# A change to a kernel

A Trainium2 kernel in Tile. Each change is traced through the code before it is run; then its result is given, and at the end why.

## The inputs

From the reference program:

~~~python
D_MODEL = 1024
BATCH = 1
SEQ = 1024
DEPTH = 1
NSA_HEADS = 8
NSA_KV_GROUPS = 2
NSA_HEAD_DIM = 64
CMP_BLOCK = 32
CMP_STRIDE = 16
CMP_HIDDEN = 128
SEL_BLOCK = 64
SEL_TOPK = 8
WINDOW = 512
Q_BLOCK = 128
GLA_HEADS = 4
GLA_DK = 64
GLA_DV = 128
GLA_CHUNK = 64
GLA_LOWRANK = 16
GLA_TAU = 16.0
D_FF = 2816
EPS = 1e-6
NEG_INF = -1e30
FORCE = 1e9
NSA_Q_W = NSA_HEADS * NSA_HEAD_DIM
NSA_KV_W = NSA_KV_GROUPS * NSA_HEAD_DIM
GLA_K_W = GLA_HEADS * GLA_DK
GLA_V_W = GLA_HEADS * GLA_DV
D_MIX = NSA_Q_W + GLA_V_W
IN_SPLITS = (NSA_Q_W, NSA_KV_W, NSA_KV_W, NSA_KV_W, NSA_KV_W, NSA_KV_W, NSA_KV_W, NSA_HEADS * 3, GLA_K_W, GLA_K_W, GLA_V_W, GLA_V_W, GLA_LOWRANK)
D_IN_PROJ = sum(IN_SPLITS)
kernel_name = 'nsa_gla_macaron_hybrid'
_drawn_inputs = setup_inputs
def setup_inputs(seed: int = 0) -> dict:
    key = jax.random.key(seed)
    ks = jax.random.split(key, 24)
    f32 = jnp.float32
    def nrm(k, shape, scale):
        return jax.random.normal(k, shape, f32) * scale
    def gain(k, n):
        return 1.0 + 0.02 * jax.random.normal(k, (DEPTH, n), f32)
    L = DEPTH
    return {
        'x': nrm(ks[0], (BATCH, SEQ, D_MODEL), 1.0),
        'ffn1_norm': gain(ks[1], D_MODEL),
        'ffn1_w_gate': nrm(ks[2], (L, D_MODEL, D_FF), D_MODEL ** -0.5),
        'ffn1_w_up': nrm(ks[3], (L, D_MODEL, D_FF), D_MODEL ** -0.5),
        'ffn1_w_down': nrm(ks[4], (L, D_FF, D_MODEL), D_FF ** -0.5),
        'mix_norm': gain(ks[5], D_MODEL),
        'w_in': nrm(ks[6], (L, D_MODEL, D_IN_PROJ), D_MODEL ** -0.5),
        'nsa_pe_k': nrm(ks[7], (L, CMP_BLOCK, NSA_HEAD_DIM), 0.02),
        'nsa_w1_k': nrm(ks[8], (L, CMP_BLOCK * NSA_HEAD_DIM, CMP_HIDDEN), (CMP_BLOCK * NSA_HEAD_DIM) ** -0.5),
        'nsa_w2_k': nrm(ks[9], (L, CMP_HIDDEN, NSA_HEAD_DIM), CMP_HIDDEN ** -0.5),
        'nsa_pe_v': nrm(ks[10], (L, CMP_BLOCK, NSA_HEAD_DIM), 0.02),
        'nsa_w1_v': nrm(ks[11], (L, CMP_BLOCK * NSA_HEAD_DIM, CMP_HIDDEN), (CMP_BLOCK * NSA_HEAD_DIM) ** -0.5),
        'nsa_w2_v': nrm(ks[12], (L, CMP_HIDDEN, NSA_HEAD_DIM), CMP_HIDDEN ** -0.5),
        'gla_w_a2': nrm(ks[13], (L, GLA_LOWRANK, GLA_K_W), GLA_LOWRANK ** -0.5),
        'gla_b_a': nrm(ks[14], (L, GLA_K_W), 0.1),
        'gla_norm': gain(ks[15], GLA_DV),
        'w_out': nrm(ks[16], (L, D_MIX, D_MODEL), D_MIX ** -0.5),
        'ffn2_norm': gain(ks[17], D_MODEL),
        'ffn2_w_gate': nrm(ks[18], (L, D_MODEL, D_FF), D_MODEL ** -0.5),
        'ffn2_w_up': nrm(ks[19], (L, D_MODEL, D_FF), D_MODEL ** -0.5),
        'ffn2_w_down': nrm(ks[20], (L, D_FF, D_MODEL), D_FF ** -0.5),
        'final_norm': 1.0 + 0.02 * jax.random.normal(ks[21], (D_MODEL,), f32),
    }
def setup_inputs(seed=0):
    import zlib
    import numpy as np
    out = dict(_drawn_inputs(seed))
    spreads = {}
    factors = {'ffn1_norm': 5.148,
     'mix_norm': 3.223,
     'nsa_pe_k': 200.0,
     'nsa_pe_v': 200.0,
     'gla_b_a': 3.404,
     'gla_norm': 21.069,
     'ffn2_norm': 29.276,
     'final_norm': 20.714}
    for name, (base, spread) in spreads.items():
        noise = np.random.default_rng([zlib.crc32(name.encode()), seed]).standard_normal(out[name].shape)
        drawn = base * np.exp(spread * noise) if base else spread * noise
        out[name] = __import__('jax').numpy.asarray(drawn.astype(out[name].dtype))
    for name, factor in factors.items():
        out[name] = (out[name] * factor).astype(out[name].dtype)
    return out
~~~

## The kernel

This version passes the check below. Parts that the changes do not touch are left out, as marked.

~~~python
from contextlib import ExitStack
import concourse.bass as bass
import concourse.tile as tile
from concourse import mybir
F32 = mybir.dt.float32
R32 = mybir.dt.float32r
BF = mybir.dt.bfloat16
I32 = mybir.dt.int32
AF = mybir.ActivationFunctionType
OP = mybir.AluOpType
AX = mybir.AxisListType
PSUM = bass.MemoryType.PSUM
D = 1024
T = 1024
# ... lines 15 to 21 left out
SCR = (3, 0)
# ... lines 23 to 25 left out
PRE, APART, DELAY, QUAD, LA, LB, LC, LD, SD, SE, AHEAD, QM, PA, PB, Y1, Y2, TB, CD, CE, CF, YY, WF, NY = 2, 8, 8, 2, 1, 2, 2, 3, 0, 2, 3, 0, 6, 6, 3, 1, 3, 0, 0, 0, 8, 5, 0
# ... lines 27 to 30 left out
class Layer:
    def __init__(self, ctx, tc, ins, out, dbg):
# ... lines 33 to 42 left out
        self.nt = pool("nt", 2)
# ... lines 44 to 52 left out
    def tick(self, n=1):
        for _ in range(n):
# ... lines 55 to 59 left out
            elif self.side:
                self.turn = True
                try:
                    next(self.side[0])
                except StopIteration:
                    self.side.pop(0)
# ... lines 66 to 70 left out
    def weight(self, i):
# ... lines 72 to 74 left out
        if any(w is self.wtile[i] for w, _ in self.wrest):
# ... lines 76 to 87 left out
    def open_slots(self, n, kind, side="left"):
        stack = ExitStack()
        new = []
        for i in range(n):
            pool = stack.enter_context(self.tc.tile_pool(name=f"{kind}{len(self.stacks)}_{i}", bufs=1, side=side))
# ... lines 93 to 95 left out
    def close_slots(self):
        stack, old = self.stacks.pop()
# ... lines 98 to 102 left out
    def take(self, kinds, name, dt=R32, shape=(128, 2, 512)):
# ... lines 104 to 110 left out
        raise ValueError(f"no slot for {name}")
    def free(self, *tiles):
        for t in tiles:
            self.vacant.append(self.home.pop(id(t))[1])
    def home_of(self, t):
        return self.home.get(id(t))
    def pairs(self, j):
        if self.ring[j] is None:
            self.ring[j] = []
            for _ in range(2):
                s = next(s for s in self.vacant if s[1] == self.ringkind)
# ... lines 122 to 140 left out
    def split(self, hi, lo, src):
        self.nc.scalar.activation(hi, src, AF.Copy)
        self.nc.vector.tensor_tensor(lo, src, hi.bitcast(F32), OP.subtract)
# ... lines 144 to 156 left out
    def fetch(self, n=1):
        for _ in range(n):
# ... lines 159 to 167 left out
            for j in range(2):
                self.nc.scalar.activation(w[j][:, 0], self.wraw[i][:, j * 512:j * 512 + 512], AF.Copy)
# ... lines 170 to 177 left out
    def squares(self, st, x, ts, k, eng, first="acc"):
        nc = self.nc
        n = st["n"] = st.get("n", 0) + 1
        if n == 1 and "acc" in st:
            sq = st["acc"]
        elif n == 1 and first == "acc":
            sq = self.nt.tile([128, 512], F32, name="acc", bufs=1)
        else:
            sq = self.nt.tile([128, 512], F32, name=first if n == 1 else "sq")
        sq = sq[:, :ts.stop - ts.start]
        nc.scalar.activation(sq, x[:, k, ts], AF.Square)
        st.setdefault("sums", []).append(sq)
        if len(st["sums"]) > 2:
            acc, prev, _ = st["sums"]
            eng.tensor_tensor(acc, acc, prev, OP.add)
            del st["sums"][1]
    def total(self, st, eng):
        acc, last = st["sums"]
        eng.tensor_tensor(acc, acc, last, OP.add)
        st["sums"] = [acc]
    def rms(self, st, bank=3):
        nc = self.nc
        sums = st["sums"]
        nt = sums[0].shape[1] // 128
        ss = (self.one_bank(bank) if isinstance(bank, int) else bank[0])[:, :nt]
        for i, sq in enumerate(sums):
            for tt in range(nt):
                nc.tensor.matmul(ss[:, tt:tt + 1], sq[:, tt * 128:tt * 128 + 128], self.ones, start=(i == 0 and tt == 0),
                                 stop=(i == len(sums) - 1 and tt == nt - 1), skip_group_check=True)
        yield
        v = self.small.tile([128, 4], F32, name="v")[:, :nt]
        nc.vector.tensor_scalar(v, ss, 1.0 / D, EPS, op0=OP.mult, op1=OP.add)
        r = self.small.tile([128, 4], F32, name="r")
        nc.gpsimd.tensor_tensor(r[:, :nt], v, self.mhalf[:, :nt], OP.pow)
        yield
        yield
        st["rb"] = (self.one_bank(bank) if isinstance(bank, int) else bank[1])[:, :nt * 128]
        for tt in range(nt):
            nc.tensor.matmul(st["rb"][:, tt * 128:tt * 128 + 128], r[:, tt:tt + 1].to_broadcast([128, 128]),
                             self.ident, start=(tt == 0), stop=(tt == nt - 1), skip_group_check=True)
        yield
    def norm(self, st, x, h, which, half, bank=3, inplace=False, wait=0, pace=1):
# ... lines 220 to 222 left out
        for _ in range(1 + wait):
# ... lines 224 to 226 left out
    def normed(self, rb, x, h, which, half, inplace=False, pace=1):
# ... lines 228 to 230 left out
        for k in range(KT + 2):
            if k > 1:
                lows.pop(0)()
            if k < KT:
                hf = x[:, k, ts] if inplace else self.nt.tile([128, 512], F32, name="hf")
                nc.vector.scalar_tensor_tensor(hf, x[:, k, ts], self.gains[:, which, k:k + 1], rb,
                                               op0=OP.mult, op1=OP.mult)
                lows.append(self.halve(h[half][k], hf))
            for _ in range(int((k + 1) * pace) - int(k * pace)):
                yield
    def halve(self, t, src):
        self.nc.scalar.activation(t[:, 0], src, AF.Copy)
        return lambda: self.nc.vector.tensor_tensor(t[:, 1], src, t[:, 0].bitcast(F32), OP.subtract)
    def lift(self, x, h, which, half, k):
# ... lines 245 to 247 left out
        nc.scalar.activation(hi, xk, AF.Copy, scale=gain)
        nc.vector.scalar_tensor_tensor(h[half][k][:, 1], xk, gain, hi.bitcast(F32), op0=OP.mult, op1=OP.subtract)
    def combine(self, x, B, std, pace=1):
        nc = self.nc
        lo, hi = slice(0, 512), slice(512, T)
# ... lines 253 to 259 left out
        for k in range(4):
            minus(x[:, k, lo], x[:, k, hi], x[:, k, lo])
# ... lines 262 to 264 left out
            minus(x[:, k + 4, hi], x[:, k + 4, hi], x[:, k, lo])
            yield from step()
        lows = []
        for name, k0, ts in (("T2", 4, hi), ("T3", 0, hi), ("T1", 0, lo), ("T4", 4, lo)):
            while self.room("TA") < (5 if self.pos[0] >= 8 * std - 2 else 9):
                self.reserve = 4 * (self.pos[0] >= 8 * std)
                if lows:
                    lows.pop(0)()
                yield
            self.reserve = 0
            t = [self.take("TA", name) for _ in range(4)]
            for k in range(4):
                if name == "T4":
                    minus(x[:, 4 + k, lo], x[:, 4 + k, lo], x[:, 4 + k, hi])
                    yield from step()
                if len(lows) == 2:
                    lows.pop(0)()
# ... lines 282 to 284 left out
        while lows:
            lows.pop(0)()
            yield from step()
    def ffn(self, w, B, rb, std, late, load, raws, hooks):
        nc = self.nc
        S, V, G, W, X, Y, Z, Q, L = [], {}, [], {}, {}, {}, {}, {}, {}
# ... lines 291 to 295 left out
        def stock():
            if not S:
                S.extend(self.take("TA", "S", F32) for _ in range(2))
            return S
        def sums(f, what):
            g, u = raws[f]
            a11, a12, a21, a22 = g[:, :512], g[:, 512:], u[:, :512], u[:, 512:]
            if what:
                V[f] = [self.take("RTA", "v", F32) for _ in range(2)]
            (s1, s2), (s3, s4) = [[t[:, i] for i in range(2)] for t in V[f]]
            for o, p, q, op in ((s1, a21, a22, OP.add), (s2, s1, a11, OP.subtract), (s3, a11, a21, OP.subtract)) \
# ... lines 307 to 313 left out
        def ready(f, q, kinds):
# ... lines 315 to 320 left out
            nc.scalar.activation(t[:, 0], a, AF.Copy)
            def low():
# ... lines 323 to 325 left out
                if q == "A22":
                    self.free(raws.pop(f)[1])
# ... lines 328 to 334 left out
        def product(f, q, b, bank, first, last, post=None, keep=False):
            def mm():
                for _ in range(999):
# ... lines 338 to 346 left out
                if not keep:
                    self.free(W.pop((f, q)))
            seq.append(((f, q), lambda kinds: ready(f, q, kinds), mm, post))
        def extra():
            if not G:
                G.extend(self.take("TA", "g", F32) for _ in range(2))
# ... lines 353 to 357 left out
        def sums2(f, t0, t1):
            if f < HK:
                if f >= std:
                    send(bd[1][f], t0)
                t = self.nt.tile([128, 512], F32, name="sq")
# ... lines 363 to 366 left out
            k, l = f - HK, L.pop(f)
            t = self.nt.tile([128, 512], F32, name="sq")
# ... lines 369 to 378 left out
        def plain(f, half):
            def gate():
                z, u = Q.pop((f, half))
                scale = None if half else rb()
                t0 = L[f][:, 0] if half else extra()[1][:, f % 2]
                t = self.nt.tile([128, 512], F32, name="acc", bufs=1) if half else t0
                if scale is not None:
                    z, u, p = *[self.nt.tile([128, 512], F32, name=n) for n in ("hf", "sq")], (z, u)
# ... lines 387 to 390 left out
                nc.vector.scalar_tensor_tensor(t, t, 1.0, z, op0=OP.add, op1=OP.mult)
                nc.vector.tensor_tensor(t, t, u, OP.mult)
                if half:
                    sums2(f, t0, t)
                    self.free(L.pop(f))
# ... lines 396 to 405 left out
            for m in range(2):
                for i in range(2):
                    product(f, f"A{m + 1}{i + 1}", f"{kind}{i + 1}{half + 1}", lambda m=m: bank(m), i == 0, i == 1,
                            (lambda: todo.append([late if half == 0 else 1, gate])) if m and i else None, half == 0)
        def snap(dst, src):
            nc.scalar.activation(dst, src, AF.Copy)
        def strassen(f):
# ... lines 413 to 421 left out
            def p1():
                st["a"] = self.nt.tile([128, 512], F32, name="hf")
                snap(st["a"], X[f])
            def p2():
                a = st["a"]
                t = st["t"] = extra()[1][:, f % 2]
                nc.vector.tensor_tensor(a, Z.pop(f), a, OP.add)
                nc.scalar.activation(t, a, AF.Tanh, scale=0.5)
                todo.append([0, lambda: nc.vector.scalar_tensor_tensor(t, t, 1.0, a, op0=OP.add, op1=OP.mult)])
            def p6():
                snap(extra()[0][:, 0], X[f])
            def p5():
                snap(G[0][:, 1], X[f])
                todo.append([0, lambda: nc.vector.tensor_tensor(G[0][:, 1], Y[f], G[0][:, 1], OP.add)])
            def p3():
                z = X.pop(f)
                t = st["t1"] = self.nt.tile([128, 512], F32, name="acc", bufs=1)
                nc.scalar.activation(t, z, AF.Tanh, scale=0.5)
                def more():
                    nc.vector.scalar_tensor_tensor(t, t, 1.0, z, op0=OP.add, op1=OP.mult)
                    nc.vector.tensor_tensor(t, t, G[0][:, 1], OP.mult)
                todo.append([0, more])
            def p4():
                t = st["t"]
                nc.vector.tensor_tensor(G[0][:, 0], Y.pop(f), G[0][:, 0], OP.add)
# ... lines 447 to 473 left out
        def stream(room, n=99):
            while loads and n and self.room("TA") > room and (len(have) < AHEAD2 or not room):
                key, srcs = loads.pop(0)
# ... lines 477 to 484 left out
        def used(key):
            uses[key] -= 1
            if not uses[key]:
                self.free(have.pop(key))
        a2, b2, s2 = {}, {}, {}
        def hi_lo(src, kinds, name):
            t = self.take(kinds, name)
            nc.scalar.activation(t[:, 0], src, AF.Copy)
            return t, lambda: minus(t[:, 1], src, t[:, 0].bitcast(F32))
        def ready2(q, k, kinds):
# ... lines 495 to 512 left out
            if q == 5:
                m = need(("M", k))
                nc.vector.tensor_tensor(s, m[:, 0], m[:, 1], OP.add)
# ... lines 516 to 533 left out
        def second(q, k):
# ... lines 535 to 546 left out
            def done(ks):
                for k in ks:
                    self.free(a2.pop((q, k)), b2.pop((q, k)))
            def store(j, cs=slice(0, 512)):
                ot, tc = og * 4 + j, slice(ts.start + cs.start, ts.start + cs.stop)
                nc.vector.scalar_tensor_tensor(x_[0][:, ot, tc], banks[one][j][:, cs], 0.25, x_[0][:, ot, tc],
                                               op0=OP.mult, op1=OP.add)
# ... lines 554 to 609 left out
        def step(i=None):
            n = at_[0]
            key, make = seq[n][:2]
            if make and key not in made:
# ... lines 614 to 620 left out
                made.add(key)
# ... lines 622 to 629 left out
        def go():
            for i, (key, _, mm, post) in enumerate(seq):
# ... lines 632 to 642 left out
                if key[0] == FT - 1 and key[1] in gone:
                    self.free(*B.pop(gone[key[1]]))
# ... lines 645 to 679 left out
    def gates_and_decays(self, gsT, gT, gates, la, wa, w3):
        nc = self.nc
        nc.scalar.activation(w3, wa, AF.Copy)
# ... lines 683 to 687 left out
        nc.vector.tensor_scalar(gates, gates, 0.5, 0.5, op0=OP.mult, op1=OP.add)
# ... lines 689 to 710 left out
    def gla(self, h, qk, la, gv, wr, og_dram, one, work):
# ... lines 712 to 760 left out
        def scores2(i, A, kp):
# ... lines 762 to 764 left out
            nc.scalar.activation(kt, kp, AF.Copy)
# ... lines 766 to 773 left out
        def inter(i, c, o, eb, kv):
# ... lines 775 to 780 left out
            if i < 7 or c == 0:
                for pr in range(2):
                    nc.vector.scalar_tensor_tensor(S[1 - c][:, pr], S[c][:, pr],
                                                   eb[:, pr, c * 64 + 63:c * 64 + 64], kv[:, c, pr],
                                                   op0=OP.mult, op1=OP.add)
        def finish(i, o, sg):
            og = self.nt.tile([128, 512], F32, name="acc", bufs=1).rearrange("p (h t) -> p h t", h=4)
# ... lines 788 to 790 left out
            nc.vector.tensor_reduce(ss, og, AX.X, OP.add)
            nc.vector.tensor_scalar(ss, ss, 4.0 / 128, 4.0 * EPS, op0=OP.mult, op1=OP.add)
            nc.gpsimd.tensor_tensor(ss, ss, self.mhalf, OP.pow)
            og = self.nt.tile([128, 512], F32, name="sq").rearrange("p (h t) -> p h t", h=4)
# ... lines 795 to 825 left out
        for i in range(8):
# ... lines 827 to 853 left out
            nc.vector.scalar_tensor_tensor(sg, sg, 1.0, p4, op0=OP.add, op1=OP.mult)
# ... lines 855 to 864 left out
    def compress(self, X, Kc, Vc, one):
# ... lines 866 to 868 left out
        W = []
# ... lines 870 to 875 left out
        def product(b):
            w1, _, pe = W[b]
# ... lines 878 to 882 left out
        for b, (w1, w2, pe) in enumerate(W):
# ... lines 884 to 886 left out
            nc.vector.tensor_reduce(pb, m.rearrange("p j h -> p h j"), AX.X, OP.add)
# ... lines 888 to 897 left out
            nc.vector.tensor_scalar(z, z, p[:, 128:129], None, op0=OP.add)
            u = one.tile([128, 126], F32, name="u")
            nc.vector.tensor_tensor(u, z, z, OP.mult)
            nc.vector.tensor_scalar(u, u, 0.044715, 1.0, op0=OP.mult, op1=OP.add)
# ... lines 902 to 904 left out
            nc.vector.scalar_tensor_tensor(u, u, 1.0, z, op0=OP.add, op1=OP.mult)
# ... lines 906 to 908 left out
            if b == 0:
                nc.tensor.matmul(p2[:64, :126], w2, u, start=True, stop=True)
                for g in range(2):
                    nc.scalar.activation(Kc[g * 64:g * 64 + 64, g, :63], p2[:64, g * 63:g * 63 + 63], AF.Copy,
                                         scale=0.5)
            else:
# ... lines 915 to 917 left out
                nc.scalar.activation(c[:63], p2[:63, :128], AF.Copy, scale=0.5)
                for g in range(2):
                    cg = c[:63, g * 64:g * 64 + 64]
                    hi = one.tile([64, 64], R32, name="hi")
                    nc.scalar.activation(hi[:63], cg, AF.Copy)
# ... lines 923 to 925 left out
    def queries(self, w, q0, h, Qfd, Q1d, K2, masks, st, early, start):
# ... lines 927 to 934 left out
        for r, half in [(0, 0), (0, 1)] + [(r, half) for half in HF for r in (1, 2, 3)]:
            p = self.fm(w + r, 128, h, half, 2 if half == HF[0] else 1) if r else q0[half]
            q = early() if (r, half ^ HF[0]) in EQ else st.tile([128, 4, 2, 128], R32, name="q")
            qf = self.nt.tile([128, 512], F32, name="hf")
            nc.scalar.activation(qf, p, AF.Copy, scale=0.125)
# ... lines 940 to 944 left out
            nc.sync.dma_start(Q1d[bs, :, :, r].rearrange("b s p t -> p (b s) t"),
                              q.bitcast(F32).rearrange("p b s t -> p (b s) t"))
            if 0 < r < 3 and half == HF[1]:
                self.later(1)
    def keys(self, w, h, K1, K2, V):
        nc = self.nc
        for b in range(2):
            for half in range(2):
                ts = slice(half * 512, half * 512 + 512)
                p = self.fm(w + 4 + b, 128, h, half, 1)
                for g in range(2):
                    pg = p[g * 64:g * 64 + 64]
                    nc.scalar.activation(K1[b, g][:64, ts], pg, AF.Copy)
                    hi = K1[b, g][:64, ts].bitcast(F32)
                    nc.scalar.activation(K1[b, g][64:, ts], hi, AF.Copy)
                    nc.vector.tensor_tensor(K2[b, g][:64, ts], pg, hi, OP.subtract)
            self.later(1)
        def multiply(p, j, i, ks=range(KT)):
            self.tm(p[:, i], w + 6, 256, h, 2 * j + i, ks, first=(i == 0), last=(i == 1))
        def store(p, j):
            for i in range(2):
                nc.scalar.activation(V[:, 2 * j + i, :, :64], p[:, i], AF.Copy)
                nc.vector.tensor_tensor(V[:, 2 * j + i, :, 64:], p[:, i],
                                        V[:, 2 * j + i, :, :64].bitcast(F32), OP.subtract)
        for j in range(4):
            p = self.bank().rearrange("p (i v d) -> p i v d", i=2, v=4)
            multiply(p, j, 0)
            multiply(p, j, 1, range(KT if j < 3 else 4))
            if j < 3:
                store(p, j)
        return lambda: multiply(p, 3, 1, range(4, 8)), lambda: store(p, 3)
    def compressed(self, b, Q, masks, scr, small, bank, out, pcd, seld):
        nc = self.nc
        cm, idb, cs = masks
        many = lambda t: t[:, :, None].to_broadcast([128, 8, 64])
        word = lambda i, n: small[:, i:i + n]
        p = scr[:, :512].rearrange("p (h n) -> p h n", h=8)
        nm, den, gc = word(0, 8), word(8, 8), word(16, 8)
        s = bank().rearrange("p (h n) -> p h n", h=8)
        nc.tensor.matmul(s, self.ident_r, Q[:, 1].bitcast(R32), start=True, stop=False,
                         skip_group_check=True)
        for r in range(4):
            nc.tensor.matmul(s[:, 2 * r:2 * r + 2], Q[:, 0, r * 128:r * 128 + 128], self.Kc, start=False, stop=(r == 3),
                             skip_group_check=True)
            if r % 2:
                yield
        nc.gpsimd.tensor_copy(gc.rearrange("p (r g) -> p r g", g=2),
                              self.gates[:, b, :24].rearrange("p (g r c) -> p r g c", g=2, r=4)[:, :, :, 0])
        yield "read"
        nc.vector.tensor_reduce(nm, s, AX.X, OP.max)
        nc.vector.tensor_tensor(p, s, many(nm), OP.subtract)
        yield
        yield
        nc.scalar.activation(p, p, AF.Exp)
        yield
        yield
        nc.vector.tensor_reduce(den, p, AX.X, OP.add)
        nc.vector.reciprocal(den, den)
        if b == 0:
            nc.vector.tensor_scalar(den, den, cs[:, 128:129], None, op0=OP.mult)
        if b < 4:
            nc.vector.tensor_tensor(den, den, gc, OP.mult)
        yield
        (nc.vector if b < 4 else nc.gpsimd).tensor_tensor(p, p, many(den), OP.mult)
        yield
        yield
        if b >= 4:
            t = scr[:, 512:768].rearrange("p (r g n) -> p r g n", r=2, g=2)
            pr = p.rearrange("p (r g) n -> p r g n", g=2)
            nc.gpsimd.tensor_tensor(t, pr[:, :2], pr[:, 2:], OP.add)
            ip = scr[:, 768:896].rearrange("p (g s f) -> p g s f", g=2, f=4)
            nc.gpsimd.tensor_tensor(ip.rearrange("p g s f -> p g (s f)"), t[:, 0], t[:, 1], OP.add)
            nc.gpsimd.tensor_tensor(p, p, many(gc), OP.mult)
            yield
            yield
            keep = cs[:, 0:64].rearrange("p (b s) -> p b s", b=4)
            add = cs[:, 64:128].rearrange("p (b s) -> p b s", b=4)
            im = word(32, 32).rearrange("p (g s) -> p g s", g=2)
            nc.vector.tensor_reduce(im, ip, AX.X, OP.add)
            nc.vector.tensor_tensor(im[:, :, 1:], im[:, :, 1:], ip[:, :, :15, 3], OP.add)
# ... lines 1025 to 1031 stand in the diff
            nc.tensor.transpose(pT[:, r * 128:r * 128 + 128],
                                p[:, 2 * r:2 * r + 2].rearrange("p g n -> p (g n)"), self.ident)
        if b >= 4:
            tri = cm[:, 256:512].rearrange("p (j i) -> p j i", i=16)[:, None].to_broadcast([128, 2, 16, 16])
            rk = word(64, 32).rearrange("p (g s) -> p g s", g=2)
            c1, c2 = [scr[:, o:o + 256].bitcast(BF).rearrange("p (g j i) -> p g j i", g=2, j=16) for o in (512, 768)]
            vi = im[:, :, None, :].to_broadcast([128, 2, 16, 16])
            vj = im[:, :, :, None].to_broadcast([128, 2, 16, 16])
            nc.vector.tensor_tensor(c1, vi, vj, OP.is_equal)
            nc.vector.tensor_tensor(c2, vi, vj, OP.is_gt)
            yield
            nc.vector.tensor_tensor(c1, c1, tri, OP.mult)
            nc.vector.tensor_tensor(c1, c1, c2, OP.add)
            yield
            nc.vector.tensor_reduce(rk, c1, AX.X, OP.add)
            sel = word(96, 32)
            nc.vector.tensor_scalar(sel.rearrange("p (s g) -> p g s", g=2), rk, 7.5, NEG, op0=OP.is_ge, op1=OP.mult)
        yield
        pt = out()
        f = scr[:, :512]
        nc.scalar.activation(f, pT, AF.Copy)
        yield
        nc.scalar.activation(pt[:, 0], f, AF.Copy)
        yield
        nc.gpsimd.tensor_tensor(pt[:, 1], f, pt[:, 0].bitcast(F32), OP.subtract)
        if b >= 4:
            for _ in range(Y1):
                yield
            sT = bank()[:32, :128]
            nc.tensor.transpose(sT, sel, self.ident)
            yield
            sv = scr[:32, 512:640]
            nc.scalar.activation(sv.bitcast(R32), sT, AF.Copy)
            nc.scalar.dma_start(seld[b - 4].rearrange("s g t -> (s g) t"), sv)
        yield
        yield
        nc.gpsimd.dma_start(pcd[b], pt.bitcast(F32))
    def braid(self, chains, apart, delay):
        chains, live, wait = list(chains), {}, 0
        for _ in range(delay):
            yield
        while chains or live:
            wait -= 1
            if chains and wait <= 0 and chains[0][0] not in live:
                slot, c = chains.pop(0)
                live[slot] = c
                wait = apart
            for slot in list(live):
                try:
                    next(live[slot])
                except StopIteration:
                    del live[slot]
            yield
    def products(self, b, br, rs, g, Q, K1, K2, masks):
        nc = self.nc
        idb, md, mw = masks[1], masks[0][:, :128], masks[0][:, 128:256]
        lo = max(0, b - 4) if br else 0
        n = (b + 1 - lo) * 128
        nr = len(rs)
        nch = 2 if n > 512 else 1
        w = n // nch
        s = self.pair()
        if nr == 4:
            s = s.rearrange("p c (i w) -> p (c i) w", i=2)
        per = 2 if nr == 4 else 1
        for i, r in enumerate(rs):
            for c in range(nch):
                k0 = lo * 128 + c * w
                for j, kk in enumerate((K1, K2)):
                    nc.tensor.matmul(s[:, i + c, :w], Q[:, j, r], kk[br, g][:, k0:k0 + w],
                                     start=(j == 0 and i % per == 0), stop=False, skip_group_check=True)
            spots = [(n - 128, md)]
            if br and b >= 4:
                spots.append((0, mw))
            for m0, m in spots:
                c = i + m0 // w
                o0 = m0 % w
                nc.tensor.matmul(s[:, c, o0:o0 + 128], idb, m, start=False, stop=(i % per == per - 1),
                                 skip_group_check=True)
        return lo, n, nch, s[:, :nr * nch, :w]
    def attention(self, queries, Q, pcd, K1, K2, V, og_dram, h0, masks, first, store):
        nc, tc, ins, gates, Vc = self.nc, self.tc, self.ins, self.gates, self.Vc
        with ExitStack() as ctx:
            pp = ctx.enter_context(tc.tile_pool(name="pp", bufs=PB))
            tp = ctx.enter_context(tc.tile_pool(name="tp", bufs=5))
            one = ctx.enter_context(tc.tile_pool(name="one", bufs=1))
            sp = ctx.enter_context(tc.tile_pool(name="sp", bufs=2))
            cnt = [0, 0]
            pp.tile([128, 640], F32, name="p", tag="p1")
            def soft(b, br, rs, g, Q):
                lo, n, nch, sv = first.pop(0) if first else self.products(b, br, rs, g, Q, K1, K2, masks)
                nr = len(rs)
                if nr * n > 640 or not br or b == 0:
                    p = pp.tile([128, 1024], F32, name="p", tag="p0", bufs=PA)
                else:
                    p = pp.tile([128, 640], F32, name="p", tag="p1")
                p = p[:, :nr * n].rearrange("p (r n) -> p r n", r=nr)
                den = sp.tile([128, 4], F32, name="den1", bufs=4)
                nm = sp.tile([128, 4], F32, name="nm1", bufs=4)
                def top():
                    if nr == 1:
                        nc.vector.tensor_reduce(nm[:, :1], sv, AX.XY, OP.max, negate=True)
                    else:
                        nc.vector.tensor_reduce(nm[:, :nr], sv, AX.X, OP.max, negate=True)
                def exp():
                    for i in range(nr):
                        nc.scalar.activation(p[:, i].rearrange("p (c w) -> p c w", c=nch), sv[:, i * nch:i * nch + nch],
                                             AF.Exp, bias=nm[:, i:i + 1], accum_out=den[:, i:i + 1])
                def scale():
                    rd = sp.tile([128, 4], F32, name="rd", bufs=4)
                    nc.vector.reciprocal(rd[:, :nr], den[:, :nr])
                    for i, r in enumerate(rs):
                        hd = g * 4 + r
                        gt = gates[:, b, hd * 3 + 1 + br:hd * 3 + 2 + br]
                        eng = nc.vector if b < SD or b < SE and i == 0 else nc.gpsimd
# ... lines 1147 to 1153 stand in the diff
                        return
                    late.pop(0)[1]()
            def tiles(b, br, g, P, st):
                lo, nk = P[0]["lo"], P[0]["nk"]
                heads = [p for u in P for p in u["p"]]
                def step(k):
                    cnt[0] += 1
                    t = self.one_bank((0, 1, 3)[cnt[0] % TB])
                    for r in range(4):
                        nc.tensor.transpose(t[:, r * 128:r * 128 + 128], heads[r][:, k * 128:k * 128 + 128],
                                            self.ident)
                    yield
                    pt = tp.tile([128, 2, 512], R32, name="pt", tag="pt")
                    if b < CF and k == 0:
                        nc.vector.tensor_copy(pt[:, 0], t)
                    else:
                        nc.scalar.activation(pt[:, 0], t, AF.Copy)
                    yield
                    nc.vector.tensor_tensor(pt[:, 1], t, pt[:, 0].bitcast(F32), OP.subtract)
                    def product():
                        if br and k == 0:
                            st["o", g] = self.one_bank(2)
                            mm(st["o", g], Vc[:, g], st["pc"][:, g], start=True, stop=False, skip_group_check=True)
                        o, v = st["o", g], V[:, lo + k, 2 * br + g]
                        last = not br and k == nk - 1
                        mm(o, v, pt[:, 0], start=False, stop=False, skip_group_check=True)
                        mm(o, v, pt[:, 1], start=False, stop=last, skip_group_check=True)
# ... lines 1181 to 1200 stand in the diff
                    nc.vector.tensor_copy(hi.bitcast(R32), lo)
                else:
                    nc.scalar.activation(hi.bitcast(R32), lo, AF.Copy)
                yield
                nc.gpsimd.tensor_tensor(lo.bitcast(R32), lo, hi, OP.subtract)
                half, ts = b // 4, slice(b % 4 * 128, b % 4 * 128 + 128)
                eng = nc.gpsimd if (b, g) == ORDER[-1] else nc.sync
                for s, t in enumerate((hi, lo)):
                    eng.dma_start(og_dram[half][g * 64:g * 64 + 64, s, 0:4, ts],
                                  t.rearrange("p (r t) -> p r t", r=4))
                stored[0] += half == 0
            ends, res = [], {}
# ... lines 1213 to 1219 stand in the diff
                if stored[0] == 8:
                    stored[0] = 0
                    for k in range(KT):
                        nc.sync.dma_start(h0[k].bitcast(F32), og_dram[0][:, :, k])
            def scores(n):
                if n >= len(units):
                    return None
                b, g, br, rs = units[n]
                if rs[0] == 0 and br:
                    i = ORDER.index((b, g)) + AHEAD
                    if i < 16:
                        Q[ORDER[i]] = queries(*ORDER[i])
                if rs[0] == 0 and br and b not in res:
                    pc = tp.tile([128, 2, 512], R32, name="pct", tag="pct", bufs=3)
                    for i in range(4):
                        nc.sync.dma_start(pc[i % 2 * 64:i % 2 * 64 + 64, i // 2].bitcast(F32),
                                          pcd[b, i // 2 * 64:i // 2 * 64 + 64, i % 2])
                    res[b] = {"pc": pc}
                return soft(b, br, rs, g, Q[b, g])
            work, done, prev, P = [], [], None, {}
            nxt = scores(0)
            for n, (b, g, br, rs) in enumerate(units):
                cur, slot[0] = nxt, n
                for d in done:
                    d[0] += 1
                if done and done[0][0] > (LA if b < QUAD else LB if b < 4 else LC if b == 4 else LD):
                    work += done.pop(0)[1]
                    quota, owed = max(len(work) * len(rs) / 4, QM), 0.5
                take = []
                if work:
                    owed += quota
                    take = [work.pop(0) for _ in range(min(int(owed), len(work)))]
                    owed -= len(take)
                cur["top"]()
                if prev:
                    prev["scale"]()
                for t in 2 * take[:2]:
                    next(t)
                cur["exp"]()
                if n == 1:
                    store()
                for t in take[:2]:
                    next(t)
                nxt = scores(n + 1)
                flush(2)
                for t in take[2:]:
                    for _ in range(3):
                        next(t)
                flush(2)
                prev = cur
                step_ends()
                P.setdefault((b, g, br), []).append(cur)
                if rs[-1] == 3:
                    done.append([0, tiles(b, br, g, P[b, g, br], res[b])])
                if (b, g, br, rs[0]) == (*ORDER[-2], 1, 0):
                    self.weights(self.wproj)
                    self.owed = 0
                    self.raws(0)
                if n == len(units) - WF:
                    self.fetch()
                elif n > len(units) - WF:
                    self.settle()
                first_half()
            prev["scale"]()
            for _, d in done:
# ... lines 1285 to 1290 stand in the diff
                if len(work) - i < 5:
                    step_ends()
                first_half()
            flush()
        return step_ends, ends
    def mixer(self, x, h, w, free_x, new_x):
        nc, tc, ins = self.nc, self.tc, self.ins
        xs = self.xs
        Qfd = self.dram.tile([8, 128, 4, 128], F32, name="Qfd")
        Q1d = self.dram.tile([8, 2, 128, 4, 128], F32, name="Q1d")
        og = [self.dram.tile([128, 2, KT, 512], F32, name=f"og{i}") for i in range(2)]
        c0 = ExitStack()
        with ExitStack() as c2:
            gp = c2.enter_context(tc.tile_pool(name="gp", bufs=1))
            la = gp.tile([128, 8, 256], F32, name="la")
            qk = gp.tile([128, 4, T], F32, name="qk")
            with ExitStack() as c1:
                one = c1.enter_context(tc.tile_pool(name="one", bufs=1))
                gsT = one.tile([96, T], R32, name="gsT")
                gT = one.tile([32, T], F32, name="gT")
                unit = one.tile([64, 1], F32, name="unit")
                nc.gpsimd.dma_start(unit, ins["c_unit"])
                X = [one.tile([128, 2, 8, 64], F32, name=f"X{b}") for b in range(2)]
                def ev(i, half, p):
                    ts = slice(half * 512, half * 512 + 512)
                    if i == 0:
                        for o in (0, 64):
                            nc.scalar.activation(gsT[o:o + 32, ts], p[:32], AF.Identity, bias=unit[:32])
                        nc.scalar.activation(gT[:, ts], p[32:64], AF.Copy)
                        nc.vector.scalar_tensor_tensor(gsT[32:64, ts], p[:32], unit[:32], gsT[:32, ts].bitcast(F32),
                                                       op0=OP.add, op1=OP.subtract)
                    elif i > 2:
                        nc.scalar.activation(qk[:, i - 3, ts], p, AF.Copy, scale=0.125 if i < 5 else 1.0)
                    else:
                        p2 = p.rearrange("p (n j e) -> p n j e", j=8, e=2)
                        for g in range(2):
                            for e in range(2):
                                f = nc.vector.tensor_copy if e else nc.scalar.copy
                                f(X[i - 1][e * 64:e * 64 + 64, g, :, half * 32:half * 32 + 32]
                                  .rearrange("p j n -> p n j"), p2[g * 64:g * 64 + 64, :, :, e])
                for half in range(2):
                    if half:
                        self.drain()
                    for i in range(3 if half else 6):
                        ev(i, half, self.fm(w + i, 64 if i == 0 else 128, h, half))
                        if half:
                            self.later(1)
                free_x()
                mc = c0.enter_context(tc.tile_pool(name="mc", bufs=1, side="right"))
                gates = self.gates = mc.tile([128, 8, 32], F32, name="gates")
                Kc = self.Kc = mc.tile([128, 2, 64], F32, name="Kc")
                Vc = self.Vc = mc.tile([128, 2, 128], R32, name="Vc")
                cp = c1.enter_context(tc.tile_pool(name="cp", bufs=2))
                wa = cp.tile([96, 256], F32, name="wa", bufs=1)
                for o in (0, 32, 64):
                    nc.gpsimd.dma_start(wa[o:o + 32], ins["w_a2"])
                w3 = cp.tile([96, 256], R32, name="w3", bufs=1)
                comp = self.compress(X, Kc, Vc, cp)
                next(comp)
                next(comp)
                self.side.append(self.braid([(0, self.gates_and_decays(gsT, gT, gates, la, wa, w3)), (1, comp)], 4, 0))
                for i, half in ((3, 1), (4, 1), (5, 1), (6, 0), (6, 1)):
                    ev(i, half, self.fm(w + i, 128, h, half))
                    if half:
                        self.later(1)
                self.drain()
            gq = c2.enter_context(tc.tile_pool(name="gq", bufs=1))
            work = c2.enter_context(tc.tile_pool(name="work", bufs=2))
            gv = gq.tile([128, 8, 512], F32, name="gv")
            gla = self.gla(h, qk, la, gv, w + 11, og, gq, work)
            next(gla)
            for i in range(8):
                p = self.one_bank(i % 2)
                self.tm(p, w + 7, 512, h, i)
                nc.scalar.activation(gv[:, i], p, AF.Copy)
            self.later(4)
            self.drain()
            next(gla)
            q0 = []
            self.nbank = 2
            for half in range(2):
                q0.append(self.fm(w + 15, 128, h, half))
            for _ in gla:
                pass
        with ExitStack() as c3:
# ... lines 1376 to 1379 left out
            V = vp.tile([128, 8, 4, 128], R32, name="V")
# ... lines 1381 to 1414 left out
            def start(half):
# ... lines 1416 to 1420 left out
                else:
                    while due:
                        load(due.pop(0))
            def chain(n, slot):
                b = EARLY[n]
                while n not in Qf or slot > 1 and HF[1] not in there:
                    yield
                if not room:
                    words = self.nt.tile([128, 512], F32, name="acc", bufs=1)
                    pairs = [self.pair() for _ in range(2)]
                    room.extend([words, [pairs[0][:, 0], pairs[1][:, 0], self.one_bank(3), pairs[0][:, 1]], {}])
                if slot not in room[2]:
                    room[2][slot] = self.ring[SCR[slot // 2]][slot % 2][0].tile([128, 1024], F32, name="scr", tag="s")
                words, banks, scr = room
                c = self.compressed(
                    b, Qf[n], masks, scr[slot], words[:, slot * 128:slot * 128 + 128], lambda: banks[slot],
# ... lines 1437 to 1446 left out
            with tc.tile_pool(name="st", bufs=1, side="right") as st:
# ... lines 1448 to 1464 left out
            h = [[self.take("T", "h") for _ in range(KT)]]
            step_ends, ends = self.attention(queries, Q, pcd, K1, K2, V, og, h[0], masks, first, store)
# ... lines 1467 to 1469 left out
        h.append([self.take("A", "h") for _ in range(KT)])
# ... lines 1471 to 1476 left out
        while ends:
# ... lines 1478 to 1487 left out
    def run(self, ffn=True):
# ... lines 1489 to 1501 left out
        h = [[self.take("AT", "h") for _ in range(KT)] for _ in range(2)]
# ... lines 1503 to 1544 left out
        def first(std):
# ... lines 1546 to 1552 left out
            for half, t0 in enumerate((0, 24)):
                yield from until(t0)
                if half:
                    for _ in range(2):
                        next(rms[0])
                for k in range(KT):
                    if half and t0 + k == 28:
                        for _ in range(2):
                            next(rms[0])
                    self.squares(ns[half], x, slice(half * 512, half * 512 + 512), k, nc.vector, "hf" if half else "acc")
                    yield from until(t0 + k + 1)
                    if half and t0 + k == 30:
                        nc.scalar.activation(rb[:, 0], ns[0]["rb"], AF.Copy)
                self.total(ns[half], nc.vector)
            yield from until(36)
            for _ in range(2):
                next(rms[1])
            yield from until(40)
            for _ in range(2):
                next(rms[1])
# ... lines 1573 to 1582 left out
            for k in range(KT + 2):
                if k > 1:
                    lows.pop(0)()
# ... lines 1586 to 1597 left out
        def post(ts, ot):
# ... lines 1599 to 1601 left out
            if "acc" not in ns2[half]:
                ns2[half]["acc"] = self.nt.tile([128, 512], F32, name="acc", bufs=1) if half else acc[0][:, 0]
# ... lines 1604 to 1611 left out
        def mixed(half):
            hm[half] = [self.take("A", "h") for _ in range(KT)]
# ... lines 1614 to 1627 left out
        step, settle, go = self.ffn(w1, B, lambda: rms_of[0][:, 0], std, 5, loader(w1), raws,
                                    {"post": post, "x": again(ins["xT"]), (10, "A22"): self.round_consts,
                                     ("2", 3, 2): lambda: self.raws(0), ("3", 0): lambda: self.later(2),
                                     (std, "A11"): lambda: self.free(*B.pop("12"), rms_of[0])})
# ... lines 1632 to 1655 left out
        def finish(st, ts, bank, wait):
            x = xb[0]
            for _ in range(wait):
# ... lines 1659 to 1681 left out
        step, settle, go = self.ffn(w2, B, lambda: None, std, 1, loader(w2), raws,
                            {"post": post2, "x": again(xs), "parts": (slice(0, 256), slice(256, 512)), (std, "A11"): lambda: self.free(*B.pop("12"))})
        for half in range(2):
            ts = slice(half * 512, half * 512 + 512)
            for i in range(2 * half, KT + 2 * half):
                ot = i % KT
                p = self.fm(i, 128, h, half)
                nc.vector.tensor_tensor(x[:, ot, ts], x[:, ot, ts], p, OP.add)
# ... lines 1690 to 1701 left out
            hg[half] = [self.take("AT" if half else "TA", "h") for _ in range(KT)]
# ... lines 1703 to 1729 left out
    at = dict(q=0, kc=512, vc=640, ks=768, vs=896, kw=1024, vw=1152, gn=1280, gq=1304, gk=1560, gv=1816,
              gr=2328, ga=2840)
# ... lines 1732 to 1736 left out
    tiles = [feat(np.concatenate([col("ga", 0, 16), zero(16), col("gn", 0, 24), zero(72)], 1))]
# ... lines 1738 to 1755 left out
def constants():
# ... lines 1757 to 1764 left out
    same = (i[:, None] <= i[None]) & (i[:, None] // 64 == i[None] // 64)
# ... lines 1766 to 1792 left out
    add = np.where(ok, np.where(forced, f(1e9), f(0)), f(-1e9)).reshape(128, 64)
    valid = (i >= 31).astype(f)[:, None]
    c["c_sel"] = np.concatenate([keep, add, valid], 1)
# ... lines 1796 to 1812 left out
~~~

## The check

Each version is built for the chip and then run in the instruction-level simulator with its race detector on. The run must end, and the outputs must be finite and agree with the reference within bounds. A version can fail by a data race, a semaphore race, a deadlock, NaN or inf, wrong values, a read of memory that it has not written, or a refusal by the build. The simulator fills memory that was never written with NaN and refuses most reads of bytes that still belong to an earlier tile. Tile gives a tile its slot at its first write; tiles of one tag take their slots in the order in which the code first writes them, while other ready work may be reordered; a deadlock over slots is found when the kernel is built. The race detector takes semaphore waits and drains, with what follows from them, as order. Queue order serves between TensorE's matmuls and transposes, except in the row-tile case below; on another engine it does not order a compute instruction's write after an earlier compute instruction's read, whatever the distance. It also counts as data races, when nothing orders them, two engines on one PSUM bank and 32-partition quadrant, reads included; two matmuls from different row tiles of one tiling mode into one bank and quadrant; and two Pool instructions in which different Q7 cores both read or both write the same 16 partitions, the cores being counted from each operand's start partition. A wait on an engine's compute instruction covers its earlier compute instructions. Most reads of SBUF or PSUM bytes last written under another tensor's name are refused, padding included.

## Change 1, to the kernel above

~~~diff
--- before.py
+++ after.py
@@ -1025,7 +1025,7 @@
             nc.vector.tensor_tensor(im, im, keep[:, b - 4, None, :].to_broadcast([128, 2, 16]), OP.mult)
             nc.vector.tensor_tensor(im, im, add[:, b - 4, None, :].to_broadcast([128, 2, 16]), OP.add)
             yield
-        for _ in range(Y2 + (b >= 4)):
+        for _ in range(Y2 + (b >= 4 or b == 0)):
             yield
         pT = bank()
         for r in range(4):
@@ -1147,7 +1147,7 @@
                         eng.tensor_scalar(p[:, i], p[:, i], rd[:, i:i + 1], gt, op0=OP.mult, op1=OP.mult)
                 return dict(p=[p[:, i] for i in range(nr)], lo=lo, nk=n // 128, top=top, exp=exp, scale=scale)
             mm = nc.tensor.matmul
-            late, slot, stored = [], [0], [0]
+            late, slot, stored, fresh = [], [0], [0], []
             def flush(keep=0):
                 while len(late) > keep:
                     if keep and late[0][0] and ends and ends[-1][1] == slot[0]:
@@ -1181,20 +1181,15 @@
                         if last:
                             ends.append((collect(b, g, o), slot[0]))
                             next(ends[-1][0])
+                            fresh[:] = [ends[-1][0]]
                     late.append((br and k == 0, product))
                     yield
                 return [step(k) for k in range(nk)]
             def collect(b, g, o):
-                f = self.nt.tile([128, 512], F32, name="sq")
-                if b < CD:
-                    nc.vector.tensor_copy(f, o)
-                else:
-                    nc.scalar.activation(f, o, AF.Copy)
+                lo = self.nt.tile([128, 512], F32, name="sq")[:64]
+                nc.scalar.activation(lo, o[64:], AF.Copy)
                 yield
-                lo = self.nt.tile([128, 512], F32, name="hf")[:64]
-                nc.scalar.activation(lo, f[64:], AF.Copy)
-                yield
-                nc.gpsimd.tensor_tensor(lo, f[:64], lo, OP.add)
+                nc.vector.tensor_tensor(lo, o[:64], lo, OP.add)
                 yield
                 hi = self.nt.tile([128, 512], F32, name="hf")[:64]
                 if b < CE:
@@ -1213,7 +1208,11 @@
             units = [(b, g, br, rs) for b, g in ORDER for br in (1, 0)
                      for rs in (((0, 1, 2, 3),) if b < QUAD else ((0, 1), (2, 3)) if b < 4 else ((0,), (1,), (2,), (3,)))]
             def step_ends():
-                for _ in range(2 * len(ends) - 1):
+                n = 2 * len(ends) - 1
+                if fresh:
+                    next(fresh.pop())
+                    n -= 1
+                for _ in range(n):
                     if ends and next(ends[0][0], ends) is ends:
                         ends.pop(0)
             def first_half():
@@ -1285,6 +1284,8 @@
                 work += d
             for i, t in enumerate(work):
                 slot[0] += 1
+                if fresh:
+                    next(fresh.pop())
                 for _ in t:
                     pass
                 flush(2)
~~~

### Trace

1. Hunks in order.
 - `compressed`: the loop before `pT = bank()` makes one more trip when `b == 0`. No buffer, bank or shape alters.
 - `attention`: a list `fresh` is added.
 - `product`: on `last`, `fresh` takes the generator just appended to `ends`.
 - `collect`: the full copy `f` (tag `sq`) and the `lo` of tag `hf` go. `lo` is now the first 64 partitions of an `sq` tile. ACT writes it from `o[64:]`, and DVE instead of Pool adds `o[:64]`. One yield fewer. PSUM bank 2 is now read at two separate steps.
 - `step_ends`: steps `fresh` first, and `n` drops by one then.
 - Tail loop: steps `fresh` before each tile step.

2. Extra yield. `Y2 + (b >= 4 or b == 0)` is 2 for b = 0, up from 1. Can another chain take the bank in between? `lambda: banks[slot]` gives each slot its own bank. `braid` starts a chain only when `chains[0][0] not in live`, so a slot has one chain at a time. `scr[slot]` and `words[:, slot * 128:...]` follow the same rule. The yield falls after `yield "read"`, so a consumer of that mark sees the same sequence. The remaining doubt is whether the chain for b = 0 ends before `pcd[0]` is loaded. `while chains or live` keeps stepping live chains until they finish; the lines that drive it are left out, so no fault can be shown here.

3. Operand legality in `collect`. `nc.scalar.activation(lo, o[64:], AF.Copy)` reads PSUM partitions 64..127 and writes SBUF partitions 0..63, 512 fp32 per partition, one bank. A move from PSUM's upper half to SBUF's lower half by the same engine stands in `keys`, where `pg = p[g * 64:...]` goes to `K1[b, g][:64, ts]`, and the old `lo` copy made the same shift from SBUF. The write is to SBUF, so the PSUM write rules do not apply.
 `nc.vector.tensor_tensor(lo, o[:64], lo, OP.add)` has one PSUM input and one SBUF input. The Trainium skill's page on PSUM allows VectorE at most one tensor input from PSUM, and this has exactly one. With a single SBUF input it is not the two-quadrant case that the VectorE page says can hang. Both operands start at partition 0, shapes are 64 by 512, and output and SBUF input coincide exactly. Pool is gone from this add, so no Pool instruction touches PSUM; its remaining subtraction reads `lo` and `hi`, both SBUF.

4. Values and written bytes. `lo` = o[64:] first, then o[:64] + o[64:]. The old code formed f[:64] + f[64:] from a plain fp32 copy, so the sum is the same. ACT writes all 64 by 512 elements of `lo` under its own name before DVE reads them; the other 64 partitions of the `sq` tile are never read. `hi` is written from `lo` (with `CE` = 0, by ACT), then Pool rewrites `lo`, then two DMAs read 64 partitions each. Nothing reads the removed `f`.

5. Does the second read of bank 2 come too late? Only these printed attention lines write bank 2: `st["o", g] = self.one_bank(2)` and its `mm` calls, since `t` takes banks 0, 1, 3 (`TB` = 3). The question is whether a new group's first product can be traced between the ACT read and the DVE read.
 In unit n, let `late` be [A_last, N0, N1] at `flush(2)`. A_last is popped; `ends` gets (gen, n), `next` issues the ACT read, and `fresh` holds gen. Length 2 stops the loop. If `late` had four entries, the next test is `late[0][0]` true with `ends[-1][1] == slot[0]`, so `flush` returns. The second `flush(2)` of unit n meets the same guard.
 Then `step_ends()` runs, unconditionally in the unit loop, and `next(fresh.pop())` issues the DVE add. Unit n+1 sets `slot[0]` to n+1, and only then may N0 run. The DVE read is therefore traced before the next write.

6. Tail loop. Iteration i raises `slot[0]`, so the guard opens; but `if fresh: next(fresh.pop())` stands before `for _ in t` and `flush(2)`. A group that ended in iteration i−1 is read in full before N0 at i. For the last four iterations `len(work) - i < 5` also runs `step_ends` after the flush.
 Does the final `flush()` with keep 0, which skips the guard, meet a pending `fresh`? Take the shortest group, b = 0: two products, N0 and the last. In the last iteration [A_last, N0, last] loses A_last; `step_ends` at that same iteration consumes `fresh`; then `flush()` runs N0 and last. No overlap. A short middle case, sequence A_last, n1, l1, n2, l2: A_last pops at S, n1 at S+1, l1 at S+2 with n2 and l2 left; `step_ends` at S+2 steps l1's generator before `flush()` issues n2. It closes too.

7. The group that ends in the final `flush()` leaves `fresh` full on return. `return step_ends, ends` hands both out. First call with one entry: n = 1, `fresh` stepped, n = 0; the next call takes the ordinary path, so `while ends` makes progress. The callers' lines are left out. If a later tile takes bank 2 before that call, its first write would wait for the old tile's release, which depends only on ACT's finished copy and the DVE add; no cycle appears from the printed part. How `one_bank` makes its tile is left out.

8. Generator counts. `collect` yields after the ACT copy, the add and the `hi` copy, then ends. `fresh` is stepped once, from the first yield to the second, so `next(fresh.pop())` cannot raise StopIteration provided nobody advanced it before. In `step_ends` the pop precedes the loop, and in the tail it precedes everything. Under `flush(2)` two groups cannot end in one slot, because the guard stops a second start, and before the final `flush()` the last `step_ends` has consumed `fresh`, so `fresh[:] =` overwrites nothing pending. The local `n` in `step_ends` does not disturb the unit loop's `n`.

9. Slots and deadlock. `nt` has 2 bufs for `sq` and 2 for `hf`. Old: `sq` held until the Pool add, `hf` held twice (lo and hi) until the DMA, so only one collect could hold both. New: one `sq` and one `hf` per collect, both until the DMA; two collects fit. A third `lo` waits for the first's DMA. That DMA needs `hi` 1, whose `hf` slot waits only on earlier `hf` tiles; these do not depend on the third `lo`. Bank 2 then waits longer for its release, delaying PE, but add, `hi`, subtraction and DMA of collect 1 need no later PE product. Could the DMA sit behind a sync load waiting on PE? The `pct` load has 3 bufs and waits on products of the `res` entry three earlier, which precede the third `lo`. No cycle closes.

10. Bank conflicts. ACT reads quadrants 2 and 3, DVE quadrants 0 and 1, and DVE also waits on ACT through `lo`. The next PE write follows both reads by Tile's own dependencies. `lo` goes ACT to DVE to ACT (`hi`) to Pool to DMA, each a true dependency with a wait.

11. Early completion: `stored[0]` still rises after the DMA starts, so `first_half` loads `og_dram[0]` after the eighth store is traced; only the moment moves.

12. Weighing: no certain fault is found. The riskiest new access is the DVE read of `o[:64]`, one step after the last product; `next(fresh.pop())` with the guard `ends[-1][1] == slot[0]` places it before the next write to bank 2. What remains is the unprinted mixer tail and the chain driver. The forecast is a pass.

Verdict before the run: it passes the check (chance of passing: 85 in 100).

### Result

The version passed the check.

## Why change 1 passed

A near version deadlocked:

~~~text
DeadlockException: Deadlock detected!
Tile hf_8496 (needed by I-8497, InstActivation from kernel.py::1198) is waiting for a slot of tag 'hf' (without tag= or offset=, a tile's tag is its name) of pool 'nt' (bufs=2); all of that tag's slots are held by hf_8441, hf_8493.
Tile pair_8565 (needed by I-8566, InstMatmult from kernel.py::1101) is waiting for a slot of tag 's' of pool 'pp2' (bufs=2); all of that tag's slots are held by pair_8471, pair_8538.
If the tiles on a line above must be live at the same time, raise bufs= for their tag or give some of them another tag.
  line 1809, in kernel: with tile.TileContext(nc) as tc:
~~~

From that version to this one:

~~~diff
--- before.py
+++ after.py
@@ -1187,5 +1187,5 @@
                 return [step(k) for k in range(nk)]
             def collect(b, g, o):
-                lo = self.nt.tile([128, 512], F32, name="hf")[:64]
+                lo = self.nt.tile([128, 512], F32, name="sq")[:64]
                 nc.scalar.activation(lo, o[64:], AF.Copy)
                 yield
~~~

The version holds because `collect` now takes one slot from each of two tags: `lo` from `sq` and `hi` from `hf`. Pool `nt` gives each of these two tags two slots, so two unfinished collects fit.

The near version differs only in giving `lo` the name `"hf"`. The message says that hf_8496, for the activation that writes `hi`, waits while hf_8441 and hf_8493 hold both slots. The ids fit this reading (likely, as the message does not name the pair): hf_8441 is the first collect's `lo`, hf_8493 the second's, and hf_8496 the first's `hi`.

`product` writes the second `lo` at once, `step_ends` steps `fresh` (the add), and only then does the loop over `ends[0]` reach the first `hi`. That `hi` needs a slot which the first `lo` keeps until its subtract and DMAs, and these need `hi`. The second `lo` is freed later still. The score tile pair_8565 likely waits because the exps on ACT stand behind that activation.

The old kernel also put both under `hf`. There, however, a new collect's immediate first step wrote `f`, tag `sq`, and its `lo` came only after the loop over `ends[0]` had finished the older collect. The rule, from the code and the message: a tile needed to release others must not share their full tag.

On a chip. No chip run of this version is shown, and a pass in the simulator leaves that open.

The trace in hindsight. The forecast was right. Step 9 decided it: "one `sq` and one `hf` per collect", so "two collects fit"; the near run shows the cost of two `hf` per collect. Step 9 also covers a third `lo`: it would wait for a slot of `sq` until the first collect's DMAs, which need the first `hi`. In the unit loop `n = 2 * len(ends) - 1` less one gives two steps with two collects open, enough for the older one's `hi`, then its subtract and DMAs. In the tail, where `step_ends` runs only in the last four iterations, the build's success carries it. Steps 2 and 7 rest on left-out lines (the chain driver, the callers of `step_ends`, `one_bank`); the pass settles those doubts for the simulator.

To carry over. When a change moves a tile's first write earlier in interleaved generators, list the first writes per tag in traced order with two instances open, and check that no tile needed to release a slot comes after all slots of its tag are taken.
